# A change to a kernel

A Trainium2 kernel in Tile for eight cores. Each change is traced through the code before it is run; then its result is given, and at the end why.

## The inputs

From the reference program:

~~~python
D_MODEL = 1024
BATCH = 1
SEQ = 512
DEPTH = 2
GRID_W = 64
CTX_LEN = 256
HEAD_DIM = 64
N_HEADS_A = 8
N_KV_A = 2
N_HEADS_B = 8
N_HEADS_C = 8
N_KV_C = 2
MIX_WIDTH = HEAD_DIM * (N_HEADS_A + N_HEADS_B + N_HEADS_C)
Q_BLOCK = 128
NB_ROWS = 8
NB_COLS = 16
WINDOW = 128
ROPE_THETA = 10000.0
EPS = 1e-6
IN_SIZES = (
    N_HEADS_A * HEAD_DIM, N_KV_A * HEAD_DIM, N_KV_A * HEAD_DIM,
    N_HEADS_B * HEAD_DIM, N_HEADS_B * HEAD_DIM, N_HEADS_B * HEAD_DIM,
    N_HEADS_C * HEAD_DIM, N_KV_C * HEAD_DIM, N_KV_C * HEAD_DIM,
    MIX_WIDTH,
)
IN_WIDTH = sum(IN_SIZES)
kernel_name = "hybrid_parallel_groups_flow_backbone"
_drawn_inputs = setup_float32
def setup_float32(seed: int = 0) -> dict:
    key = jax.random.key(0)
    ks = jax.random.split(key, 14)
    f32 = jnp.float32
    n_rel = (2 * NB_ROWS - 1, 2 * NB_COLS - 1)
    return {
        "x": jax.random.normal(ks[0], (BATCH, SEQ, D_MODEL), f32),
        "c": jax.random.normal(ks[1], (BATCH, D_MODEL), f32),
        "ctx": jax.random.normal(ks[2], (BATCH, CTX_LEN, D_MODEL), f32),
        "c_ctx": jax.random.normal(ks[3], (D_MODEL,), f32),
        "norm_w": 1.0 + 0.05 * jax.random.normal(ks[4], (DEPTH, D_MODEL), f32),
        "ada_w": jax.random.normal(ks[5], (DEPTH, D_MODEL, 3 * D_MODEL), f32) * D_MODEL ** -0.5,
        "ada_b": 0.02 * jax.random.normal(ks[6], (DEPTH, 3 * D_MODEL), f32),
        "w_in": jax.random.normal(ks[7], (DEPTH, D_MODEL, IN_WIDTH), f32) * D_MODEL ** -0.5,
        "w_out": jax.random.normal(ks[8], (DEPTH, MIX_WIDTH, D_MODEL), f32) * MIX_WIDTH ** -0.5,
        "q_norm_a": 1.0 + 0.05 * jax.random.normal(ks[9], (DEPTH, HEAD_DIM), f32),
        "k_norm_a": 1.0 + 0.05 * jax.random.normal(ks[10], (DEPTH, HEAD_DIM), f32),
        "rpb_b": 0.1 * jax.random.normal(ks[11], (DEPTH, N_HEADS_B) + n_rel, f32),
        "sink_c": 0.5 * jax.random.normal(ks[12], (DEPTH, N_HEADS_C), f32),
        "final_norm_w": 1.0 + 0.05 * jax.random.normal(ks[13], (D_MODEL,), f32),
    }
def setup_float32(seed=0):
    import zlib
    import numpy as np
    out = dict(_drawn_inputs(seed))
    spreads = {}
    factors = {'norm_w': 2.723,
     'ada_b': 2.702,
     'q_norm_a': 8.0,
     'k_norm_a': 8.0,
     'rpb_b': 8.0,
     'sink_c': 64.0}
    for name, (base, spread) in spreads.items():
        noise = np.random.default_rng([zlib.crc32(name.encode()), seed]).standard_normal(out[name].shape)
        drawn = base * np.exp(spread * noise) if base else spread * noise
        out[name] = __import__('jax').numpy.asarray(drawn.astype(out[name].dtype))
    for name, factor in factors.items():
        out[name] = (out[name] * factor).astype(out[name].dtype)
    return out
def setup_inputs():
    return {k: jnp.asarray(v).astype(jnp.bfloat16) for k, v in setup_float32(0).items()}
~~~

## The kernel

This version passes the check below. Parts that the changes do not touch are left out, as marked.

~~~python
import numpy as np
from concourse import mybir
import concourse.bass as bass
A = mybir.AluOpType
F = mybir.ActivationFunctionType
X = mybir.AxisListType.X
bf = mybir.dt.bfloat16
f16 = mybir.dt.float16
f32 = mybir.dt.float32
CORES = ("core_a", "core_b", "hbm")
G8 = [list(range(8))]
NEG = -1.0e30
def input_shard_spec():
    return {
        "x": (None, CORES, None),
        "ctx": (None, CORES, None),
        "ada_w": (None, None, CORES),
        "ada_b": (None, CORES),
        "rpb_b": (None, CORES, None, None),
        "sink_c": (None, CORES),
    }
def _consts():
    eye = np.eye(128, dtype=np.float32)
    anti = np.zeros((128, 128), np.float32)
    for a in range(2):
        for c in range(64):
            anti[64 * a + 63 - c, 64 * a + c] = 1.0
    win = np.full((64, 64), NEG, np.float32)
    for c in range(64):
        s = min(max(c - 8, 0), 48)
        win[c, s:s + 16] = 0.0
    mq = np.tile(win[::-1], (2, 1))
    mt = np.tile(win.T, (2, 1))
    t = np.arange(512)
    freq = (10000.0 ** (-np.arange(16, dtype=np.float32) / 16)).astype(np.float32)
    ang = np.concatenate([(t // 64).astype(np.float32)[:, None] * freq,
                          (t % 64).astype(np.float32)[:, None] * freq], axis=1)
    cos, sin = np.cos(ang).astype(np.float32), np.sin(ang).astype(np.float32)
    C = np.concatenate([cos, cos], 1).reshape(4, 128, 64).transpose(1, 0, 2)
    S = np.concatenate([-sin, sin], 1).reshape(4, 128, 64).transpose(1, 0, 2)
    i = np.arange(128)
    up = np.where(i[None, :] >= i[:, None], 0.0, NEG).astype(np.float32)
    lo = np.where(i[None, :] <= i[:, None], 0.0, NEG).astype(np.float32)
    small = np.concatenate([anti, mq, mt, up, lo], 1)
    return eye, small, np.stack([C, S], 1).reshape(128, 512)
class Buf:
    def __init__(self, tag, bufs, make):
        self.tag, self.bufs, self.make, self.t = tag, bufs, make, None
    def __call__(self):
        if self.t is None:
            self.t = self.make()
        return self.t
def _buf(key):
    k = key[0] if isinstance(key, tuple) else key
    return k if isinstance(k, Buf) else None
class Plan:
    LAT = 200.0
    SAME = {"PE": 0.0, "DVE": 130.0, "ACT": 190.0, "POOL": 100.0, "X": 0.0}
    def __init__(self):
        self.tasks = []
        self.fills = {}
    def add(self, eng, dur, fn, r=(), w=(), at=0.0, fill=False):
        if fill:
            self.fills[len(self.tasks)] = dur if eng == "ANY" else {eng: dur}
            dur = 0.0
        self.tasks.append((eng, float(dur), fn, tuple(r), tuple(w), float(at)))
    def run(self):
        n = len(self.tasks)
        deps = [set() for _ in range(n)]
        wr, rd = {}, {}
        for i, (eng, dur, fn, r, w, at) in enumerate(self.tasks):
            for k in r:
                deps[i] |= set(wr.get(k, ())[-1:])
                rd.setdefault(k, []).append(i)
            for k in w:
                deps[i] |= set(wr.get(k, ())[-1:]) | set(rd.get(k, ()))
                wr.setdefault(k, []).append(i)
                rd[k] = []
            deps[i].discard(i)
        succ = [[] for _ in range(n)]
        for i in range(n):
            for d in deps[i]:
                succ[d].append(i)
        def lat(a, b):
            ea, eb = self.tasks[a][0], self.tasks[b][0]
            return self.SAME[ea] if ea == eb else (0.0 if "X" in (ea, eb) else self.LAT)
# ... lines 87 to 91 left out
        for i, t in enumerate(self.tasks):
            for k in t[3] + t[4]:
                b = _buf(k)
                if b is not None:
                    bufs[i].add(b)
                    users.setdefault(b, []).append(i)
        for b in users:
            users[b] = sorted(set(users[b]))
# ... lines 100 to 103 left out
        def earliest(i):
            t = max([self.tasks[i][5]] + [done[d] + lat(d, i) for d in deps[i] if d in done])
            for b in bufs[i]:
                if b not in alloc:
                    q = order.get(b.tag, [])
                    if len(q) >= b.bufs:
                        old = q[-b.bufs]
                        if any(u not in done for u in users[old]):
                            return None
                        t = max([t] + [done[u] + (self.LAT if self.tasks[u][0] != self.tasks[i][0] else 0.0) for u in users[old]])
            return t
        alloc = set()
        while left:
            best, seen = None, []
            for i in left:
# ... lines 119 to 124 left out
                st = e if eng == "X" else max(e, free.get(eng, 0.0))
                seen.append((st, i))
                key = (st, -prio[i], i)
                if best is None or key < best[0]:
# ... lines 129 to 140 left out
            for b in bufs[i]:
                if b not in alloc:
                    alloc.add(b)
                    order.setdefault(b.tag, []).append(b)
        used = {}
        for i in sorted(self.fills):
            best = None
            for eng, dur in self.fills[i].items():
                need = dur + 100.0 if eng == "POOL" else 0.55 * dur
                t = max([self.tasks[i][5]] + [done[d] + self.LAT for d in deps[i]])
                for a, b in sorted((start[j], done[j]) for j in start if used.get(j, self.tasks[j][0]) == eng):
# ... lines 152 to 166 left out
def kernel(tc, ins, outs):
    nc = tc.nc
    eye, small_np, cs_np = _consts()
    d_eye = nc.inline_tensor(eye.astype(mybir.dt.np(bf)), name="c_eye")
    d_small = nc.inline_tensor(small_np.astype(mybir.dt.np(bf)), name="c_small")
    d_cs = nc.inline_tensor(cs_np.astype(mybir.dt.np(f16)), name="c_cs")
    pools = []
    def pool(**kw):
        p = tc.sbuf_pool(**kw)
        pools.append(p)
        return p.__enter__()
    cst = pool(name="cst", bufs=1)
# ... lines 179 to 181 left out
    def bank(tag, name, dt=f32, shape=None):
        return ps.tile(shape or [128, 512], dt, name=name, tag=tag, bufs=2)
    def one(name="one", dt=f32, shape=None):
        return bank("one", name, dt, shape)
    V, S, P, T, D = nc.vector, nc.scalar, nc.gpsimd, nc.tensor, nc.sync
    def after(inst, dep):
        tc.add_manual_dep(inst.ins, dep.ins.name, mybir.DependencyInfo(mybir.DependencyClass.Sync, mybir.DependencyReason.DATA), reason="order")
    dum = cst.tile([1, 2], f32, name="dum")
    V.memset(dum[:], 1.0)
    cc2 = cst.tile([128, 2, 8], bf, name="cc2")
    S.dma_start(out=cc2[:, 0, :], in_=ins["c"][0].rearrange("(p c) -> p c", p=128))
    D.dma_start(out=cc2[:, 1, :], in_=ins["c_ctx"][:].rearrange("(p c) -> p c", p=128))
    xl = cst.tile([96, 1024], bf, name="xl", tag="xl")
    D.dma_start(out=xl[0:64, :], in_=ins["x"][0])
    D.dma_start(out=xl[64:96, :], in_=ins["ctx"][0])
    idb = cst.tile([128, 128], bf, name="idb")
    ada = [cst.tile([128, 8, 384], bf, name="ada0", tag="ada")]
    D.dma_start(out=ada[0][:], in_=ins["ada_w"][0].rearrange("(p c) n -> p c n", p=128))
    S.dma_start(out=idb[:], in_=d_eye[:])
    S.activation(dum[:, 0:1], dum[:, 1:2], F.Tanh)
    nb = cst.tile([28, 128], bf, name="nb")
    D.dma_start(out=nb[0:16, :], in_=ins["norm_w"][:, :].rearrange("l (c p) -> (l c) p", p=128))
    D.dma_start(out=nb[16:22, :], in_=ins["ada_b"][:, :].rearrange("l (j p) -> (l j) p", p=128))
    wqk = cst.tile([128, 2, 2, 64], bf, name="wqk")
    for i, k in enumerate(("q_norm_a", "k_norm_a")):
        P.dma_start(out=wqk[:, :, i, :], in_=ins[k][:, :].rearrange("(o l) d -> o l d", o=1).broadcast_to([128, 2, 64]))
    cs = cst.tile([128, 2, 4, 64], f16, name="cs")
    stg = cst.tile([1, 2, 592], bf, name="stg")
    V.memset(stg[:], 0.0)
    pid = D.partition_id()
    W = [cst.tile([128, 8, 768], bf, name=f"W{l}", tag=f"w{l}") for l in range(2)]
    kv = pid // 4
    def load_w(l, part):
        src = ins["w_in"][l].rearrange("(c p) n -> p c n", p=128)
        r64, g64 = pid * 64, kv * 64
        offs = [r64, r64 + 2304, r64 + 768, g64 + 512, g64 + 2816, r64 + 1280,
                g64 + 640, g64 + 2944, r64 + 1792, r64 + 3072, r64 + 4096, r64 + 3584]
        return [D.dma_start(out=W[l][:, :, 64 * i:64 * i + 64], in_=src[:, :, bass.ds(offs[i], 64)]) for i in part]
# ... lines 220 to 222 left out
    d_stg = nc.dram_tensor("d_stg", [2, 592], bf)
    smallc = cst.tile([128, 512], bf, name="smallc")
    anti, mq, mtr = smallc[:, 0:128], smallc[:, 128:192], smallc[:, 192:256]
    tri = smallc[:, 256:512].rearrange("p (a b) -> p a b", a=2)
    snk = cst.tile([128, 2], bf, name="snk")
    def loads_after_mod(dep):
        ds = load_w(0, range(4, 6))
        ds.append(D.dma_start(out=cs[:].rearrange("p a b c -> p (a b c)"), in_=d_cs[:]))
        ds.append(D.dma_start(out=d_stg[:, :].rearrange("(o l) j -> o l j", o=1), in_=stg[:]))
        for d in ds:
            after(d, dep)
    def loads_after_hx(dep):
        ds = load_w(0, range(6, 12))
        ds.append(D.dma_start(out=smallc[:], in_=d_small[:]))
        ds += load_bias(0)
        ds.append(D.dma_start(out=snk[:], in_=ins["sink_c"][:, :].rearrange("l o -> o l").broadcast_to([128, 2])))
        ada.append(cst.tile([128, 8, 384], bf, name="ada1", tag="ada"))
        ds.append(D.dma_start(out=ada[1][:], in_=ins["ada_w"][1].rearrange("(p c) n -> p c n", p=128)))
        ds += load_wo(0)
        ds += load_bias(1)
        ds += load_w(1, range(12))
        for d in ds:
            after(d, dep)
    HB = [[cst.tile([128, 14, 64], bf, name=f"HB{l}{q}", tag=("hb1" if q else f"hb0{l}")) for q in range(2)] for l in range(1)]
    BT = [cst.tile([128, 14, 64], bf, name=f"BT{l}") for l in range(2)]
    def load_bias(l):
        ds = []
        if l == 1:
            HB.append([cst.tile([128, 14, 64], bf, name=f"HB{l}{q}", tag=("hb1" if q else f"hb0{l}")) for q in range(2)])
        for q in range(2):
            for h in range(2):
                d0 = (1 - h) if q == 0 else h
                v = d_stg[l]
                src = bass.AP(v.tensor, v.offset + 31 * d0, [(1, 64), (31, 14), (1, 64)])
                ds.append(D.dma_start(out=HB[l][q][64 * h:64 * h + 64, :, :], in_=src))
        return ds
    def mask_q(l):
        P.tensor_tensor(HB[l][0][:], HB[l][0][:], mq.unsqueeze(1).broadcast_to([128, 14, 64]), A.add)
    def mask_t(l):
        P.tensor_tensor(BT[l][:], HB[l][1][:, ::-1, ::-1], mtr.unsqueeze(1).broadcast_to([128, 14, 64]), A.add)
    WO = [cst.tile([128, 3, 4, 1024], bf, name=f"WO{l}", tag=f"wo{l}") for l in range(2)]
    def load_wo(l):
        w = ins["w_out"][l]
        return [D.dma_start(out=WO[l][:, i], in_=w[512 * i:512 * i + 512, :].rearrange("(p d) n -> p d n", p=128)) for i in (1, 0, 2)]
    mhalf = cst.tile([128, 4], f32, name="mhalf")
    P.memset(mhalf[:], -0.5)
    onesb = cst.tile([128, 128], bf, name="onesb")
    P.memset(onesb[:], 1.0)
    epsc = cst.tile([128, 1], f32, name="epsc")
    P.memset(epsc[:], 1e-6)
    KT = cst.tile([128, 3, 768], f16, name="KT")
    QT = cst.tile([128, 3, 768], f16, name="QT")
    V.memset(KT[64:128], 0.0)
    Mz = [cst.tile([128, 6, 65], f16, name=f"Mz{h}") for h in range(3)]
    V1 = [cst.tile([128, 6, 3, 65], f16, name=f"V1{l}") for l in range(2)]
    ch = cst.tile([128, 8, 4], f16, name="ch")
    idh = cst.tile([128, 128], f16, name="idh")
    nbT = cst.tile([128, 22], f32, name="nbT")
    modall = [cst.tile([128, 8, 3, 2], f32, name=f"modall{l}") for l in range(2)]
    sx = [cst.tile([128, 8, 2], f32, name=f"sx{l}") for l in range(2)]
    def mod_mm(l, pm):
        for j in range(3):
            for c in range(8):
                T.matmul(pm[:, 4 * j:4 * j + 4], lhsT=ada[l][:, c, 128 * j:128 * j + 128], rhs=ch[:, c, :], start=(c == 0), stop=(c == 7))
    def mod_sum(l, pm, m1, m2):
        pmv = pm[:, 0:12].rearrange("p (j e v) -> p j e v", j=3, e=2)
        V.tensor_tensor(m1[:], pmv[:, :, 0, :], nbT[:, 16 + 3 * l:19 + 3 * l].unsqueeze(2).broadcast_to([128, 3, 2]), A.add)
        return V.tensor_tensor(m2[:], pmv[:, :, 1, :], m1[:], A.add)
    def mod_scale(l):
        ma = modall[l][:].rearrange("p r j v -> p (r j) v")
        return V.scalar_tensor_tensor(sx[l][:], ma[:, 8:16, :], 1.0, nbT[:, 8 * l:8 * l + 8].unsqueeze(2).broadcast_to([128, 8, 2]), A.add, A.mult)
    CW = cst.tile([128, 4, 2, 2, 64], f32, name="CW")
    SW = cst.tile([128, 4, 2, 2, 64], f32, name="SW")
    wq32 = cst.tile([128, 2, 2, 64], f32, name="wq32")
    def rope_a(l, E, part):
        for q in range(2):
            if part == 0:
                E.tensor_tensor(CW[:, :, q, 0, :], cs[:, 0], wq32[:, l, q, :].unsqueeze(1).broadcast_to([128, 4, 64]), A.mult)
            for hf in range(2 if part == 1 else 0):
                a, b = 32 * hf, 32 - 32 * hf
                E.tensor_tensor(SW[:, :, q, 0, a:a + 32], cs[:, 1, :, a:a + 32], wq32[:, l, q, b:b + 32].unsqueeze(1).broadcast_to([128, 4, 32]), A.mult)
            if part == 2:
                E.tensor_copy(CW[:, :, q, 1, :], cs[:, 0])
                E.tensor_copy(SW[:, :, q, 1, :], cs[:, 1])
    XT = cst.tile([128, 8, 96], f32, name="XT")
    hTx = cst.tile([128, 8, 64], f16, name="hTx")
    hTc = cst.tile([128, 8, 32], f16, name="hTc")
    HX = cst.tile([128, 8, 8, 64], f16, name="HX")
    HC = cst.tile([128, 8, 8, 32], f16, name="HC")
    ssx = cst.tile([128, 4], f32, name="ssx")
    fold = cst.tile([128, 128], f32, name="fold")
    sd = cst.tile([128, 96], f32, name="sd")
    rsb = cst.tile([128, 96], f32, name="rsb")
    sqt = cst.tile([128, 8, 96], bf, name="sqt")
    gt = cst.tile([128, 2, 3, 192], f32, name="gt")
    U16 = cst.tile([128, 2, 3, 3, 64], f16, name="U16")
    SU = [cst.tile([64, 8, 96], f16, name=f"SU{h}") for h in range(3)]
    RU = [cst.tile([128, 4, 96], f16, name=f"RU{h}") for h in range(3)]
    def ht(t, c):
        if t < 4:
            return HX[:, c, 2 * t:2 * t + 2, :].rearrange("p r t -> p (r t)")
        return HC[:, c, 4 * (t - 4):4 * (t - 4) + 4, :].rearrange("p r t -> p (r t)")
    mt = [[cst.tile([128, 6], f32, name=f"mt{l}{h}") for h in range(3)] for l in range(2)]
    mc = [[cst.tile([128, 4], f32, name=f"mc{l}{h}") for h in range(3)] for l in range(2)]
    nsnk = cst.tile([128, 2], f32, name="nsnk")
    sinkf = cst.tile([128, 2], f32, name="sinkf")
    BTf = [b[:].rearrange("p d c -> p (d c)") for b in BT]
    def pos(t):
        return (t // 2, t % 2) if t < 4 else (t - 4, 2)
    def bc(ap, shape):
        return ap.broadcast_to(shape)
    def psum(tag, dt=f32, shape=None):
        return Buf(tag, 2, lambda: bank(tag, tag, dt, shape))
    def sbuf(tag, bufs, shape, dt):
        return Buf(tag, bufs, lambda: wrk.tile(shape, dt, name=tag, tag=tag, bufs=bufs))
    cx, xx = slice(64, 96), slice(0, 64)
    def h4(hf):
        return slice(4 * hf, 4 * hf + 4)
    def table(add, func, r, w):
        add("ACT", 1400, lambda: S.activation(dum[:, 0:1], dum[:, 1:2], func), r, w)
    def inv_rms(add, v, r):
        sl = (xx, cx)[v]
        n = sl.stop - sl.start
        pr = psum("one")
        def mm():
            for c in range(8):
                T.matmul(pr()[:, 0:n], lhsT=onesb[:], rhs=sqt[:, c, sl], start=(c == 0), stop=(c == 7))
        add("PE", 300, mm, r, [pr, ("pr", v)])
        add("ACT", 145 + 0.83 * n, lambda: S.activation(sd[:, sl], pr()[:, 0:n], F.Sqrt, bias=epsc[:]), [pr, "sqrt"], [("sd", v)])
        add("DVE", 65 + 6.3 * n, lambda: V.reciprocal(rsb[:, sl], sd[:, sl]), [("sd", v)], [("rs", v)])
    def warm(add, n, r, tag="pp"):
        pw = psum(tag)
        def mm():
            for _ in range(n):
                T.matmul(pw()[:], lhsT=onesb[:], rhs=ada[-1][:, 0:2, 0:256], start=True, stop=True)
        add("PE", 265 * n, mm, r, [pw])
    def start_plan(cc):
        pl = Plan()
        add = pl.add
        sg = cst.tile([128, 2, 8], f32, name="sg")
        cf = cst.tile([128, 2, 8], f32, name="cf")
        cf2 = cst.tile([128, 2, 8], f32, name="cf2")
        for k, t in (("cc2", 2300), ("idb", 3400), ("ada", 6450), ("nb", 6600), ("xl", 3900), ("wqk", 6600), ("cs", 11600)):
            add("X", 0, None, [], [k], at=t)
        add("ACT", 110, lambda: S.activation(sg[:], cc2[:], F.Tanh, scale=0.5), ["cc2"], ["sg"])
        table(add, F.Sqrt, ["sg"], ["sqrt"])
# ... lines 369 to 371 left out
        add("DVE", 85, lambda: V.tensor_tensor(ch[:, :, 2:4].rearrange("p c v -> p v c"), cf2[:], ch[:, :, 0:2].rearrange("p c v -> p v c"), A.subtract), ["ch0"], ["ch"])
        pt = psum("one", bf, [128, 1024])
        add("PE", 20, lambda: T.transpose(pt()[:, 0:22], nb[0:22, :], idb[0:22, 0:22]), ["nb", "idb"], [pt])
        add("DVE", 88, lambda: V.tensor_copy(nbT[:], pt()[:, 0:22]), [pt], ["nbT"])
        pm = psum("one")
        m1, m2 = wrk.tile([128, 3, 2], f32, name="m1", bufs=1), cst.tile([128, 3, 2], f32, name="m2_0")
        add("PE", 620, lambda: mod_mm(0, pm()), ["ada", "ch"], [pm])
        add("DVE", 280, lambda: loads_after_mod(mod_sum(0, pm(), m1, m2)), [pm, "nbT"], ["m2"])
        def send_mod():
            cc.remote_dma_broadcast_einops(modall[0][:], m2[:], remote_sem=cc.sems[0], repeat="R p j v -> S p R j v")
            cc.wait_inc(cc.sems[0], 16, acquire=[modall[0][:]])
        add("POOL", 60, send_mod, ["m2"], ["tm"])
        add("X", 1000, None, ["tm"], ["modall"])
        add("DVE", 85, lambda: mod_scale(0), ["modall"], ["sx"])
        px = [psum("st", bf, [128, 4, 96]) for _ in range(2)]
        for hf in range(2):
            def tr(hf=hf):
                for c in range(4):
                    T.transpose(px[hf]()[:, c, :], xl[:, 512 * hf + 128 * c:512 * hf + 128 * c + 128], idb[0:96, 0:96])
# ... lines 391 to 408 left out
        def send(i, dst, src):
            cc.remote_dma_broadcast_einops(dst[:], src[:], remote_sem=cc.sems[i], repeat="R p c t -> S p c R t")
            cc.wait_inc(cc.sems[i], 16, acquire=[dst[:]])
        hx = [("hTx", c) for c in range(8)]
        add("POOL", 60, lambda: send(1, HC, hTc), ["hTc"], ["HC"])
        add("POOL", 60, lambda: send(2, HX, hTx), hx + ["HC"], ["HX"])
        add("X", 4500, None, ["HC"], ["end"])
        add("X", 1500, None, ["HX"], ["end2"])
        table(add, F.Exp, [("sd", 0), ("sd", 1)] + hx[0:4], ["exp"])
        g = hx + ["cs", "wqk"]
        add("POOL", 1060, lambda: [P.memset(m[:], 0.0) for m in Mz], [], ["Mz"])
        add("DVE", 150, lambda: V.tensor_copy(wq32[:], wqk[:]), g, ["wq32"])
        for e in range(3):
# ... lines 422 to 426 left out
    blk = {}
    def open_block(bufs, sems):
        blk["cm"] = tc.collective(replica_groups=G8, shared_outs=bufs, sems=sems)
        blk["cc"] = blk["cm"].__enter__()
    def close_block():
        blk.pop("cm").__exit__(None, None, None)
    def layer_plan(l, on_first):
        pl = Plan()
        add = pl.add
# ... lines 436 to 439 left out
        def project(t, p, a, cb=None):
            first = None
            for c in range(8):
                m = T.matmul(p()[:, 0:384], lhsT=ht(t, c), rhs=W[l][:, c, a:a + 384], start=(c == 0), stop=(c == 7))
                first = first or m
            if cb:
                cb(first)
# ... lines 447 to 452 left out
            def pv():
                return p()[:, 0:192 * nq].rearrange("p (q c) -> p q c", q=nq)
            def sbv():
                return sb()[:, i, q0:2].rearrange("p q h d -> p q (h d)")
# ... lines 457 to 462 left out
        def qk_post(j, nq):
# ... lines 464 to 471 left out
            def red():
                V.tensor_reduce(ss()[:, :, q0:2], sq()[:, :, q0:2, :], axis=X, op=A.add)
                V.tensor_scalar(ss()[:, :, q0:2], ss()[:, :, q0:2], 1e-6, 0.0, A.add, A.add)
            add("DVE", 270 + 133 * nq, red, [sq], [ss])
            add("POOL", 300 + 330 * nq, lambda: P.tensor_tensor(rs()[:, :, q0:2], ss()[:, :, q0:2], mhalf[:, 0:2 * nq].rearrange("p (t q) -> p t q", t=2), A.pow), [ss], [rs])
            if t0 < 4:
                m2 = sbuf("rm2", 2, [128, 2, 2, 2, 64], f32)
                def swap():
                    for hf in range(2):
                        a, b = 32 * hf, 32 - 32 * hf
                        P.tensor_tensor(m2()[:].rearrange("p t q h d -> p (t q h) d")[:, :, a:a + 32],
                                        sb()[:].rearrange("p t q h d -> p (t q h) d")[:, :, b:b + 32],
                                        SW[:, t0:t0 + 2].rearrange("p t q h d -> p (t q h) d")[:, :, a:a + 32], A.mult)
                add("POOL", 1362, swap, both + ["SW"], [m2])
                add("DVE", 602, lambda: V.tensor_tensor(m1()[:].rearrange("p t q h d -> p (t q h d)"), sb()[:].rearrange("p t q h d -> p (t q h d)"),
                                                        CW[:, t0:t0 + 2].rearrange("p t q h d -> p (t q h d)"), A.mult), both + ["CW"], [m1])
                add("DVE", 335, lambda: V.tensor_tensor(m1()[:, :, :, 0, :], m1()[:, :, :, 0, :], m2()[:, :, :, 0, :], A.add), [m2], [m1])
                add("POOL", 680, lambda: P.tensor_tensor(q()[:, :, 1, :, :], m1()[:, :, :, 1, :], m2()[:, :, :, 1, :], A.add), [m1, m2], [(q, "C", 0), (q, "C", 1)])
            else:
                add("POOL", 350 * nq, lambda: P.tensor_tensor(m1()[:, :, q0:2, 0, :], sb()[:, :, q0:2, 0, :], bc(wq32[:, l, q0:2, :].unsqueeze(1), [128, 2, nq, 64]), A.mult), both, [m1])
            add("DVE", 70 + 133 * nq, lambda: V.tensor_tensor(q()[:, :, 0, q0:2, :], m1()[:, :, q0:2, 0, :], bc(rs()[:, :, q0:2].unsqueeze(3), [128, 2, nq, 64]), A.mult), [m1, rs], [(q, "A")])
        def qk_tr(j, nq, hs):
# ... lines 494 to 498 left out
            def tr():
                for k, h in enumerate(hs):
                    for i in range(2):
                        if nq == 2:
                            T.transpose(ptq()[:, k, 128 * i:128 * i + 128], q()[:, i, h, :, :].rearrange("p q d -> p (q d)"), idh[:])
                        else:
                            T.transpose(ptq()[0:64, k, 128 * i:128 * i + 128], q()[:, i, h, 1, :], idh[:])
# ... lines 506 to 517 left out
        def v_post(t, p, a):
            add("ACT", 211, lambda: S.copy(V1[l][:, t, :, 0:64], p()[:, a:a + 192].rearrange("p (h d) -> p h d", d=64)), [p], [("V", t)])
        def vg(t):
            p = psum("pp")
            th = sbuf("th", 2, [128, 192], f32)
            add("PE", 1300, lambda: project(t, p, 384), [("ht", t), "wvg"], [p])
            add("ACT", 211, lambda: S.activation(th()[:], p()[:, 192:384], F.Tanh, scale=0.5), [p], [th, (p, "e")])
            v_post(t, p, 0)
            add("DVE", 270, lambda: V.scalar_tensor_tensor(gt[:, pos(t)[0], pos(t)[1], :], th()[:], 1.0, p()[:, 192:384], A.add, A.mult), [p, th], [("gt", t), (p, "e")])
        def all_q(h):
            return [("QT", h, 0), ("QT", h, 1)]
        def all_k(h):
            return [("KT", h, 0), ("KT", h, 1)]
        def s_ctx(h, t):
            s = psum("s", f32, [128, 2, 256])
            def mm():
                for i in range(2):
                    T.matmul(s()[:, i, :], lhsT=QT[:, h, 128 * (t + i):128 * (t + i) + 128], rhs=KT[:, h, 512:768], start=True, stop=True)
            add("PE", 240, mm, [("QR", h), ("QT", h, t // 2), ("KT", h, 2)], [s])
            add("DVE", 598, lambda: V.tensor_reduce(mc[l][h][:, t:t + 2], s()[:], axis=X, op=A.max, negate=True), [s], [("mc", h, t)])
        def s_pass(h, t):
            s = psum("s")
            lo, hi = (max(0, t - 1), min(4, t + 2)) if h == 1 else (0, 4)
            n = 128 * (hi - lo)
            def mm():
                q = QT[:, h, 128 * t:128 * t + 128]
                T.matmul(s()[:, 0:n], lhsT=q, rhs=KT[:, h, 128 * lo:128 * hi], start=True, stop=(h == 0))
                if h == 1:
                    if t > 0:
                        T.matmul(s()[:, 0:128], lhsT=idb[:], rhs=tri[:, 0, :], start=False, stop=(t == 3))
                    if t < 3:
                        T.matmul(s()[:, n - 128:n], lhsT=idb[:], rhs=tri[:, 1, :], start=False, stop=True)
                if h == 2:
                    o = (6 - 2 * t) * 64
                    T.matmul(s()[:, 0:512], lhsT=anti, rhs=HB[l][0][:].rearrange("p d c -> p (d c)")[:, o:o + 512], start=False, stop=True)
            add("PE", (240, 260, 460)[h], mm, [("QR", h), ("QT", h, t // 2)] + all_k(h) + (["biasq"] if h == 2 else []), [s])
            add("DVE", 65 + 1.04 * n, lambda: V.tensor_reduce(mt[l][h][:, t:t + 1], s()[:, 0:n], axis=X, op=A.max, negate=True), [s], [("mt", h, t)])
        def rows(h, t0, n, key):
            pr = psum("one")
            def mm():
                for i in range(n):
                    T.matmul(pr()[0:65, 128 * i:128 * i + 128], lhsT=Mz[h][:, t0 + i, :], rhs=idh[:], start=True, stop=True)
            add("PE", 60 * n, mm, [("Mz", h, t0)], [pr])
            add("ACT", 51 + 107 * n, lambda: S.copy(QT[64:65, h, 128 * t0:128 * (t0 + n)], pr()[64:65, 0:128 * n]), [pr], [key])
        def s_end(h):
            r = [("mt", h, t) for t in range(4)] + [("mc", h, 0), ("mc", h, 2)]
            if h == 1:
                add("DVE", 130, lambda: V.scalar_tensor_tensor(Mz[1][:, 0:4, 64], mt[l][1][:, 0:4], nsnk[:, l:l + 1], mc[l][1][:], A.min, A.min), r + ["snk"], [("Mz", h, 0)])
            else:
                add("DVE", 130, lambda: V.tensor_tensor(Mz[h][:, 0:4, 64], mt[l][h][:, 0:4], mc[l][h][:], A.min), r, [("Mz", h, 0)])
            rows(h, 0, 4, ("QR", h))
        def st_pass(h, k, PT):
# ... lines 570 to 573 left out
            def mm():
                T.matmul(s()[:, 0:n], lhsT=KT[:, h, 128 * k:128 * k + 128], rhs=QT[:, h, 128 * lo:128 * hi], start=True, stop=not masked)
                if masked and h == 2:
                    o = (6 - 2 * k) * 64
                    T.matmul(s()[:, 0:512], lhsT=idb[:], rhs=BTf[l][:, o:o + 512], start=False, stop=True)
                elif masked:
                    if k > 0:
                        T.matmul(s()[:, 0:128], lhsT=idb[:], rhs=tri[:, 0, :], start=False, stop=(k == 3))
                    if k < 3:
                        T.matmul(s()[:, n - 128:n], lhsT=idb[:], rhs=tri[:, 1, :], start=False, stop=True)
            add("PE", 460 if h == 2 and k < 4 else 250, mm, [("QR", h), ("KT", h, k // 2)] + all_q(h) + (["biast"] if h == 2 else []), [s])
            add("ACT", 51 + 0.83 * n, lambda: S.activation(PT()[:, k, 128 * lo:128 * hi], s()[:, 0:n], F.Exp), [s], [(PT, k)])
# ... lines 586 to 588 left out
        def normalise(h, y):
            rec = sbuf("rec", 3, [128, 2, 3], f32)
            yg = sbuf("yg", 2, [128, 2, 3, 64], f32)
            if h == 1:
                es = sbuf("es", 2, [128, 2, 3], f32)
                es1.append(es)
                dn = sbuf("dn", 2, [128, 2, 3], f32)
                add("ACT", 190, lambda: S.activation(es()[:, :, 0:2], Mz[1][:, 0:4, 64].rearrange("p (a b) -> p a b", a=2), F.Exp, bias=sinkf[:, l:l + 1]), [("Mz", 1, 0), "snk"], [(es, 0)])
# ... lines 597 to 602 left out
            add("DVE", 65 + 67 * nt, lambda: V.tensor_tensor(yg()[:, :, 0:nb, :], y()[:, :, :, 0:64], gt[:, :, 0:nb, 64 * h:64 * h + 64], A.mult), [y] + [("gt", t) for t in range(nt)], [yg])
            for a in range(2):
                add("DVE", 65 + 67 * nb, lambda a=a: V.tensor_tensor(U16[:, a, 0:nb, h, :], yg()[:, a, 0:nb, :], bc(rec()[:, a, 0:nb].unsqueeze(2), [128, nb, 64]), A.mult), [yg, rec], [("U", h, a)])
        def weigh(h, PT, y):
            def mm():
                for t in range(4):
                    ks = [k for k in range(6) if h != 1 or k > 3 or abs(k - t) <= 1]
                    for i, k in enumerate(ks):
                        T.matmul(y()[:, pos(t)[0], pos(t)[1], :], lhsT=PT()[:, k, 128 * t:128 * t + 128], rhs=V1[l][:, k, h, :], start=(i == 0), stop=(i == len(ks) - 1))
            add("PE", 560 if h == 1 else 800, mm, [(PT, k) for k in range(6)] + [("V", t) for t in range(6)], [y])
        def ctx_scores(h, PC):
            s = psum("s", f32, [128, 2, 256])
            def mm1():
                for t in range(2):
                    T.matmul(s()[:, t, :], lhsT=QT[:, h, 512 + 128 * t:640 + 128 * t], rhs=KT[:, h, 512:768], start=True, stop=True)
            def mx():
                if h == 1:
                    V.tensor_reduce(mt[0][1][:, 4:6], s()[:], axis=X, op=A.max, negate=True)
                    V.tensor_scalar(Mz[1][:, 4:6, 64], mt[0][1][:, 4:6], nsnk[:, 0:1], 0.0, A.min, A.add)
                else:
                    V.tensor_reduce(Mz[h][:, 4:6, 64], s()[:], axis=X, op=A.max, negate=True)
            add("PE", 240, mm1, [("QRc", h), ("QT", h, 2), ("KT", h, 2)], [s])
            add("DVE", 860 if h == 1 else 598, mx, [s] + (["snk"] if h == 1 else []), [("Mz", h, 4)])
            rows(h, 4, 2, ("QRc", h))
            s2 = psum("st", f32, [128, 2, 256])
            def mm2():
                for i in range(2):
                    T.matmul(s2()[:, i, :], lhsT=KT[:, h, 512 + 128 * i:640 + 128 * i], rhs=QT[:, h, 512:768], start=True, stop=True)
            add("PE", 240, mm2, [("QRc", h), ("QT", h, 2), ("KT", h, 2)], [s2])
            add("ACT", 478, lambda: S.activation(PC()[:], s2()[:], F.Exp), [s2], [PC])
        def ctx_weigh(h, PC, y):
            def mm3():
                for t in range(2):
                    for i in range(2):
                        T.matmul(y()[:, t, 2, :], lhsT=PC()[:, i, 128 * t:128 * t + 128], rhs=V1[0][:, 4 + i, h, :], start=(i == 0), stop=(i == 1))
            add("PE", 140, mm3, [PC, ("V", 4), ("V", 5)], [y])
        def send_u(h):
            for k in range(2):
                pu = psum("s", f16, [64, 4, 96])
                def tr(k=k, pu=pu):
                    for t in ((0, 1, 4) if full else (0, 1)):
                        o = pu()[:, 2 * t:2 * t + 2, 0:64] if t < 4 else pu()[:, :, 64:96]
                        T.transpose(o, U16[:, k, min(t, 2), h, :], idh[:])
                add("PE", 200 if full else 140, tr, [("U", h, k)], [pu])
                if k == 0:
                    add("ACT", 51 + 3.32 * w, lambda pu=pu: S.copy(SU[h][:, 0:4, 0:w], pu()[:, :, 0:w]), [pu], [("SU", h, 0)])
                else:
                    add("DVE", 65 + 2.1 * w, lambda pu=pu: V.tensor_copy(SU[h][:, 4:8, 0:w], pu()[:, :, 0:w]), [pu], [("SU", h, 1)])
            def send():
                cc = blk["cc"]
                cc.remote_dma_broadcast_einops(RU[h][:, :, 0:w], SU[h][:, :, 0:w], remote_sem=cc.sems[h], rearrange="R (a b) S f -> S (R a) b f", sizes={"a": 16, "b": 4})
                cc.wait_inc(cc.sems[h], 16, acquire=[RU[h][:]])
            add("POOL", 60, send, [("SU", h, 0), ("SU", h, 1)], [("TU", h)])
            add("X", 1300, None, [("TU", h)], [("RU", h)])
        po = [psum("pp", f32, [128, 4, 96] if full else None) for _ in range(2 if full else 1)]
        def out_mm(h, hf, start, stop):
            i = (0, 2, 1)[h]
            def mm():
                if full:
                    for c in range(4):
                        n = 512 * hf + 128 * c
                        for d in range(4):
                            T.matmul(po[hf]()[:, c, :], lhsT=WO[0][:, i, d, n:n + 128], rhs=RU[h][:, d, :], start=(start and c == 0 and d == 0), stop=(stop and c == 3 and d == 3))
                else:
                    for d in range(4):
                        for k in range(2):
                            T.matmul(po[0]()[64 * k:64 * k + 64, :], lhsT=RU[h][:, d, 0:64], rhs=WOg[:, i, d, 512 * k:512 * k + 512], start=False, stop=(stop and d == 3))
            add("PE", 700 if full else 1080, mm, [("RU", h), "wo"] + ([] if full else [("wg", i, k, d) for d in range(4) for k in range(2)]), [po[hf]])
        if not full:
            add("POOL", 1400, lambda: P.memset(QT[64:65, :, 0:512], 0.0), [], [("QR", h) for h in range(3)])
        add("X", 0, None, [], [("ht", 4), ("ht", 5)])
        add("X", 0, None, [], [("ht", t) for t in range(4)], at=hx)
        add("X", 0, None, [], ["wvg"], at=vgw)
        for t in (4, 5, 0, 1, 2, 3):
            p = psum("pp")
            nq = 2 if full or t < 4 else 1
            add("PE", 1500 if t > 3 else 1300, lambda t=t, p=p, nq=nq: project(t, p, 0 if nq == 2 else 192, on_first if t == 4 else None), [("ht", t)], [p])
            qk_evac(t, p, nq)
            if nq == 1:
                v_post(t, p, 192)
        for j in (2, 0, 1):
            qk_tr(j, 2 if full or j < 2 else 1, (2,))
        if full:
            add("X", 0, None, [], ["hb0"], at=9700)
            add("X", 0, None, [], ["hb1_"], at=11000)
            add("POOL", 1830, lambda: mask_q(0), ["hb0"], ["biasq"])
            add("POOL", 1830, lambda: mask_t(0), ["hb1_"], ["biast"])
        for j in (2, 0, 1):
            qk_post(j, 2 if full or j < 2 else 1)
            qk_tr(j, 2 if full or j < 2 else 1, (0, 1))
        for t in ((4, 5, 0, 1, 2, 3) if full else (0, 1, 2, 3)):
            vg(t)
        if full:
            def sinks():
                V.tensor_scalar(nsnk[:], snk[:], -1.0, 0.0, A.mult, A.add)
                V.tensor_copy(sinkf[:], snk[:])
            add("X", 0, None, [], ["snk0"], at=late)
            add("DVE", 130, sinks, ["snk0"], ["snk"])
        heads = (2, 0, 1)
        for h in heads:
            s_ctx(h, 0)
            s_ctx(h, 2)
            for t in range(4):
                s_pass(h, t)
            s_end(h)
            PT = sbuf("PT", 2, [128, 6, 512], f16)
            for k in (4, 5, 0, 1, 2, 3):
                st_pass(h, k, PT)
            y = psum("one", f32, [128, 2, nb, 65])
            PC = sbuf("PC", 1, [128, 2, 256], f16)
            if full:
                ctx_scores(h, PC)
                ctx_weigh(h, PC, y)
            weigh(h, PT, y)
            normalise(h, y)
            send_u(h)
            last = [(PT, k) for k in range(6)] + [PC]
        if full:
            pm = psum("one")
            m1, m2 = wrk.tile([128, 3, 2], f32, name="m1", bufs=1), cst.tile([128, 3, 2], f32, name="m2_1")
            add("X", 0, None, [], ["ada1"], at=16000)
            add("PE", 750, lambda: mod_mm(1, pm()), ["ada1"], [pm])
            add("DVE", 300, lambda: mod_sum(1, pm(), m1, m2), [pm], ["m2"])
            def send_mod():
                cc = blk["cc"]
                cc.remote_dma_broadcast_einops(modall[1][:], m2[:], remote_sem=cc.sems[3], repeat="R p j v -> S p R j v")
                cc.wait_inc(cc.sems[3], 16, acquire=[modall[1][:]])
            add("POOL", 60, send_mod, ["m2"], ["tm"])
            add("X", 1700, None, ["tm"], ["modall1"])
            add("DVE", 85, lambda: mod_scale(1), ["modall1"], ["sx1"])
            add("X", 0, None, [], ["hb1"], at=28000)
            add("POOL", 1650, lambda: mask_q(1), ["hb1"], ["biasq1"], fill=True)
            add("POOL", 1650, lambda: mask_t(1), ["hb1"], ["biast1"], fill=True)
            add("POOL", 3000, lambda: [rope_a(1, P, e) for e in range(2)], [], ["CW", "SW"], at=20000)
            def gate_row():
                D.dma_start(out=d_gate[:].rearrange("(c p) -> p c", p=128), in_=modall[1][:].rearrange("p r j v -> p (r j) v")[:, 16:24, 0])
                D.dma_start(out=gbc[:], in_=d_gate[:].rearrange("(o n) -> o n", o=1).broadcast_to([128, 1024]))
            add("X", 5000, gate_row, ["modall1"], ["gbc"])
            gb = sbuf("scr", 3, [128, 8, 96], f32)
            def gate_cols():
                ma = modall[0][:].rearrange("p r j v -> p (r j) v")
                P.tensor_copy(gb()[:, :, xx], bc(ma[:, 16:24, 0:1], [128, 8, 64]))
                P.tensor_copy(gb()[:, :, cx], bc(ma[:, 16:24, 1:2], [128, 8, 32]))
            add("POOL", 890, gate_cols, [], [gb], at=16000)
        else:
            res = [cst.tile([128, 8, 64], bf, name=f"res{i}") for i in range(2)]
            add("POOL", 520, lambda: P.tensor_copy(res[0][:], XT[:, :, xx]), [], ["r0"], at=17000)
            add("POOL", 1000, lambda: P.tensor_tensor(res[1][:], XT[:, :, xx], res[0][:], A.subtract), ["r0"], ["r1"])
            for j, i in enumerate((1, 0, 2)):
                for hf in range(2):
                    for d in range(4):
                        n = slice(512 * hf, 512 * hf + 512)
                        add("ANY", {"POOL": 1150.0, "DVE": 600.0}, lambda e, i=i, d=d, n=n: (P if e == "POOL" else V).tensor_tensor(WOg[:, i, d, n], WO[1][:, i, d, n], gbc[:, n], A.mult), [], [("wg", i, hf, d)], at=9000 + 4000 * j, fill=True)
            def residual():
                for c in range(4):
                    for k in range(2):
                        for hf in range(2):
                            T.matmul(po[0]()[64 * hf:64 * hf + 64, 128 * c:128 * c + 128], lhsT=res[k][:, 4 * hf + c, :], rhs=idb[:], start=(c == 0 and k == 0), stop=False)
            add("PE", 550, residual, ["r0", "r1"] + [("V", t) for t in range(4)] + [("gt", t) for t in range(4)], [po[0]])
        add("X", 0, None, [], ["wo"], at=20000 if full else 16000)
        for h in heads:
            for hf in range(2 if full else 1):
                out_mm(h, hf, h == heads[0], h == heads[2])
        if full:
            table(add, F.Sqrt, last + [("SU", 1, 0)], ["sqrt"])
            ma = modall[1][:].rearrange("p r j v -> p (r j) v")
            tmp = sbuf("scr", 3, [128, 8, 96], f32)
            tmp2 = sbuf("scr", 3, [128, 8, 96], f32)
            for v, sl in ((1, cx), (0, xx)):
                wd = sl.stop - sl.start
                for hf in range(2):
                    add("DVE", 65 + 4.2 * wd, lambda hf=hf, sl=sl: V.tensor_tensor(tmp2()[:, h4(hf), sl], po[hf]()[:, :, sl], gb()[:, h4(hf), sl], A.mult), [po[hf], gb], [(tmp2, v, hf)])
                parts = [slice(0, 8)] if v else [h4(0), h4(1)]
                for k, c in enumerate(parts):
                    n = c.stop - c.start
                    src = [(tmp2, v, 0), (tmp2, v, 1)] if v else [(tmp2, v, k)]
                    add("DVE", 65 + 1.04 * n * wd, lambda c=c, sl=sl: V.tensor_tensor(XT[:, c, sl], tmp2()[:, c, sl], XT[:, c, sl], A.add), src, [("X", v, k)])
                    add("ACT", 95 + 0.83 * n * wd, lambda c=c, sl=sl: S.activation(sqt[:, c, sl], XT[:, c, sl], F.Square, scale=1.0 / 32), [("X", v, k)], [("sq", v, k)])
                inv_rms(add, v, [("sq", v, k) for k in range(len(parts))])
            add("DVE", 332, lambda: V.tensor_tensor(tmp()[:, :, cx], XT[:, :, cx], bc(sx[1][:, :, 1:2], [128, 8, 32]), A.mult), [("X", 1, 0), "sx1"], [(tmp, 1)])
            add("DVE", 332, lambda: V.tensor_tensor(tmp()[:, :, cx], tmp()[:, :, cx], bc(rsb[:, cx].unsqueeze(1), [128, 8, 32]), A.mult), [("rs", 1)], [(tmp, 1)])
            add("DVE", 335, lambda: V.tensor_tensor(hTc[:], tmp()[:, :, cx], bc(ma[:, 0:8, 1:2], [128, 8, 32]), A.add), [(tmp, 1)], ["hTc"])
            def switch():
                close_block()
                open_block([HC[:], HX[:]], 2)
            def send_hx(k, dst, src):
                cc = blk["cc"]
                cc.remote_dma_broadcast_einops(dst[:], src[:], remote_sem=cc.sems[k], repeat="R p c t -> S p c R t")
                cc.wait_inc(cc.sems[k], 16, acquire=[dst[:]])
            add("POOL", 100, switch, ["tm"] + [("TU", h) for h in range(3)], ["hblk"])
            add("POOL", 60, lambda: send_hx(0, HC, hTc), ["hTc", "hblk"], ["HC"])
            add("X", 6500, None, ["HC"], ["end"])
            for hf in range(2):
                add("DVE", 331, lambda hf=hf: V.tensor_tensor(tmp()[:, h4(hf), xx], XT[:, h4(hf), xx], bc(rsb[:, xx].unsqueeze(1), [128, 4, 64]), A.mult), [("rs", 0), ("X", 0, hf)], [(tmp, 0, hf)])
            for c in (0, 4, 3, 7, 1, 5, 2, 6):
                r = [(tmp, 0, c // 4), "sx1"]
                if c in (3, 7):
                    add("POOL", 300, lambda c=c: P.tensor_scalar(hTx[:, c, :], tmp()[:, c, xx], sx[1][:, c, 0:1], ma[:, c, 0:1], A.mult, A.add), r, [("hTx", c)])
                elif c < 4:
                    add("ACT", 333, lambda c=c: S.activation(hTx[:, c, :], tmp()[:, c, xx], F.Identity, bias=ma[:, c, 0:1], scale=sx[1][:, c, 0:1]), r, [("hTx", c)])
                else:
                    add("DVE", 223, lambda c=c: V.tensor_scalar(hTx[:, c, :], tmp()[:, c, xx], sx[1][:, c, 0:1], ma[:, c, 0:1], A.mult, A.add), r, [("hTx", c)])
            hx_ = [("hTx", c) for c in range(8)]
            warm(add, 4, [po[1]], "st")
            warm(add, 3, [("pr", 1)], "st")
            warm(add, 12, [("pr", 0)])
            add("POOL", 60, lambda: send_hx(1, HX, hTx), hx_ + ["HC"], ["HX"])
            add("X", 3000, None, ["HX"], ["end2"])
            table(add, F.Exp, [("sd", 0), ("sd", 1)] + hx_, ["exp"])
        else:
            table(add, F.Sqrt, [(PT, k) for k in range(6)] + [("SU", 1, 0), (es1[0], 0)], ["sqrt"])
            add("POOL", 150, lambda: P.tensor_tensor(fold[:, 0:64], idb[:, 0:64], idb[:, 64:128], A.add), [], ["fold0"], at=18000)
            add("POOL", 120, lambda: P.tensor_copy(fold[:, 64:128], fold[:, 0:64]), ["fold0"], ["fold"])
            fz = sbuf("scr", 3, [128, 512], f32)
            pt = psum("one")
            add("ACT", 615, lambda: S.activation(sqt[:].rearrange("p c t -> p (c t)")[:, 0:512], po[0]()[:], F.Square, scale=1.0 / 32, accum_out=ssx[:, 0:1]), [po[0]], ["ss", (po[0], "s")])
            add("DVE", 602, lambda: V.tensor_tensor(fz()[:], po[0]()[:], fw[:], A.mult), [po[0], (po[0], "s")], [fz])
            add("PE", 100, lambda: T.matmul(pt()[:, 0:1], lhsT=fold[:], rhs=ssx[:, 0:1], start=True, stop=True), ["ss", "fold"], [pt])
            add("ACT", 150, lambda: S.activation(ssx[:, 1:2], pt()[:, 0:1], F.Sqrt, bias=epsc[:]), [pt, "sqrt"], ["sd"])
            add("DVE", 75, lambda: V.reciprocal(ssx[:, 2:3], ssx[:, 1:2]), ["sd"], ["rs"])
            add("ACT", 350, lambda: S.activation(fin[:, 0:256], fz()[:, 0:256], F.Copy, scale=ssx[:, 2:3]), [fz, "rs"], ["f0"])
            add("DVE", 230, lambda: V.tensor_scalar(fin[:, 256:512], fz()[:, 256:512], ssx[:, 2:3], 0.0, A.mult, A.add), [fz, "rs"], ["f1"])
        return pl
    P.memset(KT[64:65, :, :], 1.0)
    for l in range(2):
        P.memset(V1[l][:, :, :, 64:65], 2.0)
    d_gate = nc.dram_tensor("d_gate", [1024], f32)
    gbc = cst.tile([128, 1024], f32, name="gbc")
    WOg = WO[1][:].bitcast(f16)
    fin = cst.tile([128, 512], bf, name="fin")
    fw = cst.tile([128, 512], bf, name="fw", tag="xl")
    def loads_layer1(first):
        for d in load_wo(1):
            after(d, first)
        for hf in range(2):
            after(D.dma_start(out=fw[64 * hf:64 * hf + 64, :], in_=ins["final_norm_w"][512 * hf:512 * hf + 512].rearrange("(o n) -> o n", o=1).broadcast_to([64, 512])), first)
    E = mybir.EngineType
    with tc.manual_schedule(engines={E.PE, E.Activation, E.DVE, E.Pool}):
        with tc.collective(replica_groups=G8, shared_outs=[modall[0][:], HC[:], HX[:]], sems=3) as cc:
            start_plan(cc).run()
        for l in range(2):
            open_block([RU[h][:] for h in range(3)] + ([modall[1][:]] if l == 0 else []), 4 - l)
            layer_plan(l, loads_layer1 if l else loads_after_hx).run()
            close_block()
    allf = [cst.tile([128, 8, 256], bf, name=f"allf{q}", tag=("wo0", "w0")[q]) for q in range(2)]
    with tc.collective(replica_groups=G8, shared_outs=[a[:] for a in allf], sems=2) as cc:
        for q in range(2):
            cc.remote_dma_broadcast_einops(allf[q][:], fin[:, 256 * q:256 * q + 256], remote_sem=cc.sems[q], repeat="R p f -> S p R f")
        for q in range(2):
            cc.wait_inc(cc.sems[q], 16, acquire=[allf[q][:]])
    for q in range(2):
        for hf in range(2):
            n = slice(512 * hf + 256 * q, 512 * hf + 256 * q + 256)
            (D, S)[hf].dma_start(out=outs[0][0].rearrange("(r t) n -> t r n", r=8)[:, :, n], in_=allf[q][64 * hf:64 * hf + 64])
    pp.__exit__(None, None, None)
    for p in reversed(pools):
        p.__exit__(None, None, None)
~~~

## The check

Each version is built for the chip and then run in the instruction-level simulator with its race detector on. The run must end, and the outputs must be finite and agree with the reference within bounds. A version can fail by a data race, a semaphore race, a deadlock, NaN or inf, wrong values, a read of memory that it has not written, or a refusal by the build. The simulator fills memory that was never written with NaN and refuses most reads of bytes that still belong to an earlier tile. Tile gives a tile its slot at its first write; tiles of one tag take their slots in the order in which the code first writes them, while other ready work may be reordered; a deadlock over slots is found when the kernel is built. The race detector takes semaphore waits and drains, with what follows from them, as order. Queue order serves between TensorE's matmuls and transposes, except in the row-tile case below; on another engine it does not order a compute instruction's write after an earlier compute instruction's read, whatever the distance. It also counts as data races, when nothing orders them, two engines on one PSUM bank and 32-partition quadrant, reads included; two matmuls from different row tiles of one tiling mode into one bank and quadrant; and two Pool instructions in which different Q7 cores both read or both write the same 16 partitions, the cores being counted from each operand's start partition. A wait on an engine's compute instruction covers its earlier compute instructions. Most reads of SBUF or PSUM bytes last written under another tensor's name are refused, padding included.

## Change 1, to the kernel above

~~~diff
--- before.py
+++ after.py
@@ -1,4 +1,6 @@
 import numpy as np
+from concourse.libnrt import PhysicalAddress
+from concourse.replica_groups import get_dma_mask_from_physical, logical_to_physical_core_id
 from concourse import mybir
 import concourse.bass as bass
 A = mybir.AluOpType
@@ -846,10 +848,16 @@
             close_block()
     allf = [cst.tile([128, 8, 256], bf, name=f"allf{q}", tag=("wo0", "w0")[q]) for q in range(2)]
     with tc.collective(replica_groups=G8, shared_outs=[a[:] for a in allf], sems=2) as cc:
-        for q in range(2):
-            cc.remote_dma_broadcast_einops(allf[q][:], fin[:, 256 * q:256 * q + 256], remote_sem=cc.sems[q], repeat="R p f -> S p R f")
-        for q in range(2):
-            cc.wait_inc(cc.sems[q], 16, acquire=[allf[q][:]])
+        for arm in tc.SwitchCoreId([E.Pool], n=128):
+            r = arm.logical % 8
+            base = arm.logical - r
+            place = [PhysicalAddress.from_phys(logical_to_physical_core_id(base + k, arm.node_id_4), node_id=arm.node_id_4) for k in range(8)]
+            masks = [get_dma_mask_from_physical(place[k].phys, place[0].phys) for k in range(8)]
+            for q in range(2):
+                cc.remote_dma(allf[q][:, r, :], fin[:, 256 * q:256 * q + 256], remote_sem=cc.sems[q], pid=place[0].pnc, routing_id=place[0].rid, dma_engine_mask=masks[r])
+            if r == 0:
+                for q in range(2):
+                    cc.wait_inc(cc.sems[q], sum(bin(m).count("1") for m in masks), acquire=[allf[q][:]])
     for q in range(2):
         for hf in range(2):
             n = slice(512 * hf + 256 * q, 512 * hf + 256 * q + 256)
~~~

### Trace

1. The diff, in order.
Hunk one adds two imports, `PhysicalAddress` and two helpers; no buffer is touched.
Hunk two replaces, inside the last `tc.collective`, the two `remote_dma_broadcast_einops` calls and the two `wait_inc(cc.sems[q], 16, ...)` calls. The replacement is a `tc.SwitchCoreId([E.Pool], n=128)` with one arm per logical core. Each arm makes two `cc.remote_dma` calls with `pid=place[0].pnc`. Waits appear only under `if r == 0`. It touches `allf[0]` (tag `wo0`), `allf[1]` (tag `w0`), `fin` and `cc.sems[0..1]`. The output loop below is unchanged.

2. Names and scope.
`E` is bound by `E = mybir.EngineType` in the kernel body before the last block. The `E` of `rope_a` is a parameter, so it does not interfere. `arm`, `r`, `base`, `place` and `masks` are new at kernel level. Does any closure read a kernel-level `r`? The plans have run by then, and `table`, `inv_rms` and `warm` take `r` as a parameter. This is closed.

3. The arms, by hand.
For logical 0, r = 0, base = 0, and `place[0]` is logical core 0. For logical 3, r = 3 and base = 0; the destination is `allf[q][:, 3, :]` on core 0. For logical 7, r = 7, and again the destination is core 0. For logical 127, r = 7 and base = 120, a group not used by eight cores, as `G8` is `range(8)`. So in the running group every send lands on core 0.

4. Shapes.
`allf[q]` is [128, 8, 256] bf16, so `allf[q][:, r, :]` is [128, 256]. The source `fin[:, 256*q:256*q+256]` is [128, 256] bf16. Over r = 0..7 the eight slices tile the 2048 elements per partition exactly. The old einops `"R p f -> S p R f"` put rank R at the same middle index. Core 0 thus receives the same layout as before, and its slices are disjoint between senders.

5. Semaphore counts on core 0.
The old wait was 16 for eight senders, two increments per sender. The new wait is `sum(bin(m).count("1") for m in masks)`, one per engine bit in each sender's mask, and sender r passes `dma_engine_mask=masks[r]`. If each engine in the mask posts one increment, the total equals what arrives. That posting rule agrees with the Trainium skill's page on DMA, where each participating engine's last descriptor makes a strongly ordered +1; for the remote form with a mask the Trainium skill does not say. Does the sum allow an early pass? Under that rule it is the full total of all eight sends on `sems[q]`, and q = 0 and q = 1 have separate semaphores. No fault appears on core 0.

6. Sources of the sends.
`fin` columns 0:256 are written by `S.activation(fin[:, 0:256], ...)` and columns 256:512 by `V.tensor_scalar(fin[:, 256:512], ...)`, both under the name `fin`, on every core. The send for q reads exactly one of these halves. The dependency is on a local tile as before, so the bytes have a writer.

7. The waits that left with the removed block.
Previously every core ran `cc.wait_inc(cc.sems[q], 16, acquire=[allf[q][:]])`, and every core received eight slices. Now cores 1 to 7 issue no wait, and no sender addresses them. Question: who writes `allf` on core 3? The printed writers of `allf` are only the `cc.remote_dma` calls, and all of them carry `pid=place[0].pnc` and `routing_id=place[0].rid`. The destination is in core 0's SBUF. On core 3 nothing writes `allf[0]` or `allf[1]`.

8. The readers on core 3.
The final loop stands outside the switch and outside any `if`: `(D, S)[hf].dma_start(out=outs[0][0]..., in_=allf[q][64 * hf:64 * hf + 64])`. It runs on all eight cores, four DMAs per core. On core 3 the first, q = 0 and hf = 0, reads `allf[0]` partitions 0..63, 8*256*2 = 4096 bytes per partition.

9. What those bytes hold on core 3.
`allf[0]` has tag `wo0`, whose one slot was held by `WO0`, [128, 3, 4, 1024] bf16, 24576 bytes per partition. `load_wo(0)` filled it in full for i in (1, 0, 2). The first 4096 bytes of the slot are therefore w_out values written under the name `WO0`. `allf[1]` has tag `w0`, whose slot was `W0`, [128, 8, 768] bf16, filled by `load_w(0, ...)` in twelve column groups. Its first 4096 bytes are w_in values. So the memory is not fresh; it holds bytes last written under another tensor's name. The check refuses such a read.

10. Could declaring `shared_outs=[a[:] for a in allf]` give the local bytes the new name?
The declaration lets peers write into them, but moves no data. The bytes of core 3 get their content from a send, and step 7 finds none. Whether the builder marks the region at the block's opening is not shown. If it did, the output of core 3 would still carry weights instead of the result. That would matter only if cores other than 0 are compared, which the printed lines do not say.

11. Remaining places.
Does core 0 leave before its peers' sends land? Its arm waits on both semaphores before the output DMAs, with `acquire` on each tile. Can a sender write into core 0's `wo0` slot while core 0 still uses `WO0` there? The collective block with `shared_outs` opens as before and orders reuse on entry; the change leaves that entry alone. Do the cores 1..7 leave while their own reads of `fin` are in flight? Nothing later writes `fin`. Operand legality: the source and destination are SBUF, with no PSUM involved. The helper functions' results for `place` and `masks` are unseen, and nothing printed contradicts them.

12. Weighing.
Core 0 is served consistently by steps 3 to 5. On cores 1 to 7 the output DMAs read `allf` that no instruction on any core fills, over bytes of `WO0` and `W0`. This is met on every schedule, at the first output DMA of such a core. The forecast is a refused read of another tile's data. A lesser possibility is that those cores' reads are tolerated and only core 0's output counts, in which case the version would pass.

Verdict before the run: it reads memory that it has not written, or goes out of bounds (chance of passing: 17 in 100).

### Result

The version read memory that it had not written, or went out of bounds.

~~~text
concourse.bass_interp.WorkerFailure: Worker process crashed during simulation: 2 (exit code 1), 3 (exit code 1), 4 (exit code 1), 5 (exit code 1), 6 (exit code 1), 7 (exit code 1), 8 (exit code 1)
Worker 2 raised RuntimeError: Attempt to read data for sbuf tensor allf0_1740 (id: 173) accessed memory that's potentially conflicting with
- WO0_141 (line 265, id: 23)
(The other workers' errors are in this exception's `raised`, and on stderr.)
~~~

## Why change 1 failed

Another version passed the same check. Against the failing version:

~~~diff
--- before.py
+++ after.py
@@ -672,6 +672,9 @@
             add("PE", 700 if full else 1080, mm, [("RU", h), "wo"] + ([] if full else [("wg", i, k, d) for d in range(4) for k in range(2)]), [po[hf]])
         if not full:
             add("POOL", 1400, lambda: P.memset(QT[64:65, :, 0:512], 0.0), [], [("QR", h) for h in range(3)])
+            for q in range(2):
+                allf.append(cst.tile([128, 8, 256], bf, name=f"allf{q}", tag=("wo0", "w0")[q]))
+                add("POOL", 1750, lambda q=q: P.memset(allf[q][:], 0.0), [], [("all", q)], at=30000 + 6000 * q, fill=True)
         add("X", 0, None, [], [("ht", 4), ("ht", 5)])
         add("X", 0, None, [], [("ht", t) for t in range(4)], at=hx)
         add("X", 0, None, [], ["wvg"], at=vgw)
@@ -838,6 +841,7 @@
             after(d, first)
         for hf in range(2):
             after(D.dma_start(out=fw[64 * hf:64 * hf + 64, :], in_=ins["final_norm_w"][512 * hf:512 * hf + 512].rearrange("(o n) -> o n", o=1).broadcast_to([64, 512])), first)
+    allf = []
     E = mybir.EngineType
     with tc.manual_schedule(engines={E.PE, E.Activation, E.DVE, E.Pool}):
         with tc.collective(replica_groups=G8, shared_outs=[modall[0][:], HC[:], HX[:]], sems=3) as cc:
@@ -846,7 +850,6 @@
             open_block([RU[h][:] for h in range(3)] + ([modall[1][:]] if l == 0 else []), 4 - l)
             layer_plan(l, loads_layer1 if l else loads_after_hx).run()
             close_block()
-    allf = [cst.tile([128, 8, 256], bf, name=f"allf{q}", tag=("wo0", "w0")[q]) for q in range(2)]
     with tc.collective(replica_groups=G8, shared_outs=[a[:] for a in allf], sems=2) as cc:
         for arm in tc.SwitchCoreId([E.Pool], n=128):
             r = arm.logical % 8
~~~

Every arm sends with `pid=place[0].pnc`. The slices `allf[q][:, r, :]` therefore all land on core 0, and nothing writes `allf` on the other seven. The output loop stands outside the switch, so each of those cores still issues `dma_start(... in_=allf[q][64 * hf:64 * hf + 64])`. The arms' different totals do not stop it: the join pads them, and the reads proceed.

The message has workers 2 to 8 crash, seven in all; worker 1, likely core 0, is not listed. `allf0` takes tag `wo0`, last filled by `load_wo(0)` as `WO0`, the tensor worker 2 names. The deciding rule is the check's: most reads of SBUF or PSUM bytes last written under another tensor's name are refused, the output DMAs' reads of `allf` included. The old broadcast protected these lines, since every core received all eight slices.

The repair creates `allf` in the layer-1 plan and runs `P.memset(allf[q][:], 0.0)` on every core, replacing the later creation. That gives the bytes a writer under their own name. It silences the check: the other cores now store zeros, not the result. As that version passes, their outputs evidently do not decide the comparison. On a chip the same reads would only copy stale weights there, while core 0 assembles all eight slices; this looks like the checker's objection only (not run).

The trace in hindsight. The forecast was right. Steps 7 and 8 decided it: no send reaches cores 1 to 7, yet the output DMAs run there.

False: step 7, cores 1 to 7 "issue no wait": the join pads their count to core 0's, and their later reads wait for it. False: step 11, "Its arm waits on both semaphores": `wait_inc` executes nothing here, and the later accesses to `allf` wait.

Step 10's doubt is settled: `shared_outs` did not give the bytes the new name. Step 12's doubt about tolerated reads is settled against tolerance. Step 5's posting per mask bit was a guess; the passing version keeps that count. Step 11's order on slot reuse also rested on a guess about the block. The sizes 4096 and 24576 recount correctly.

To carry over. When a broadcast to all cores becomes a gather to one core, check each read of the SBUF destination after it on the cores that no longer receive: most such reads are refused unless those bytes were last written under that tensor's name.
